# A change to a kernel

A Trainium2 kernel in raw Bass. Each change is traced through the code before it is run; then its result is given, and at the end why.

## The inputs

From the reference program:

~~~python
D_MODEL = 1024
BATCH = 1
SEQ = 256
DEPTH = 2
D_FF = 2816
A_HEADS = 8
A_KV_HEADS = 2
A_HEAD_DIM = 64
WINDOW = 128
A_BLOCK = 128
B_HEADS = 4
B_KEY_DIM = 128
B_VAL_DIM = 128
B_CHUNK = 64
C_HEADS = 16
C_Q_RANK = 256
C_KV_RANK = 256
C_NOPE = 64
C_ROPE = 32
C_V = 64
C_QBLOCK = 128
ROPE_THETA = 10000.0
LN_EPS = 1e-5
RMS_EPS = 1e-6
DEEPNORM_ALPHA = (2 * DEPTH) ** 0.25
DEEPNORM_BETA = (8 * DEPTH) ** -0.25
N_EVEN = (DEPTH + 1) // 2
N_ODD = DEPTH // 2
N_SUB = 3
A_Q_W = A_HEADS * A_HEAD_DIM
A_KV_W = A_KV_HEADS * A_HEAD_DIM
B_K_W = B_HEADS * B_KEY_DIM
B_V_W = B_HEADS * B_VAL_DIM
HYB_SPLITS = (A_Q_W, A_KV_W, A_KV_W, B_K_W, B_K_W, B_K_W, B_V_W, B_V_W)
HYB_IN = sum(HYB_SPLITS)
HYB_OUT = A_Q_W + B_V_W
MLA_DOWN = C_Q_RANK + C_KV_RANK + C_ROPE
F32 = jnp.float32
kernel_name = 'hybrid_swa_hgrn2_mla_macaron_deepnorm_adaln'
_drawn_inputs = setup_inputs
def setup_inputs(seed: int = 0) -> dict:
    key = jax.random.key(seed)
    ks = jax.random.split(key, 24)
    nrm = lambda k, shape, s: jax.random.normal(k, shape, F32) * s
    d = D_MODEL
    return {
        'x': nrm(ks[0], (BATCH, SEQ, d), 1.0),
        'c': nrm(ks[1], (BATCH, d), 1.0),
        'positions': jnp.broadcast_to(jnp.arange(SEQ, dtype=jnp.int32), (BATCH, SEQ)),
        'ada_w': nrm(ks[2], (DEPTH, d, N_SUB * 3 * d), 0.1 * d ** -0.5),
        'ada_b': nrm(ks[3], (DEPTH, N_SUB * 3 * d), 0.01),
        'ln_g': 1.0 + nrm(ks[4], (DEPTH, N_SUB, d), 0.01),
        'ln_b': nrm(ks[5], (DEPTH, N_SUB, d), 0.01),
        'ffn_w_gate': nrm(ks[6], (DEPTH, 2, d, D_FF), d ** -0.5),
        'ffn_w_up': nrm(ks[7], (DEPTH, 2, d, D_FF), d ** -0.5),
        'ffn_w_down': nrm(ks[8], (DEPTH, 2, D_FF, d), DEEPNORM_BETA * D_FF ** -0.5),
        'hyb_w_in': nrm(ks[9], (N_EVEN, d, HYB_IN), d ** -0.5),
        'hyb_w_out': nrm(ks[10], (N_EVEN, HYB_OUT, d), DEEPNORM_BETA * HYB_OUT ** -0.5),
        'attn_sink': nrm(ks[11], (N_EVEN, A_HEADS), 0.5),
        'hgrn_lb_logits': nrm(ks[12], (DEPTH + 1, B_K_W), 0.1),
        'hgrn_norm_w': 1.0 + nrm(ks[13], (N_EVEN, B_HEADS, B_VAL_DIM), 0.01),
        'mla_w_down': nrm(ks[14], (N_ODD, d, MLA_DOWN), d ** -0.5),
        'mla_q_norm': 1.0 + nrm(ks[15], (N_ODD, C_Q_RANK), 0.01),
        'mla_kv_norm': 1.0 + nrm(ks[16], (N_ODD, C_KV_RANK), 0.01),
        'mla_w_uq': nrm(ks[17], (N_ODD, C_Q_RANK, C_HEADS * (C_NOPE + C_ROPE)), C_Q_RANK ** -0.5),
        'mla_w_ukv': nrm(ks[18], (N_ODD, C_KV_RANK, C_HEADS * (C_NOPE + C_V)), C_KV_RANK ** -0.5),
        'mla_w_out': nrm(ks[19], (N_ODD, C_HEADS * C_V, d), DEEPNORM_BETA * (C_HEADS * C_V) ** -0.5),
    }
def setup_inputs(seed=0):
    import zlib
    import numpy as np
    out = dict(_drawn_inputs(seed))
    spreads = {}
    factors = {'ada_b': 6.899,
     'attn_sink': 8.0,
     'hgrn_lb_logits': 8.0,
     'hgrn_norm_w': 8.0,
     'mla_q_norm': 8.0,
     'mla_kv_norm': 8.0}
    for name, (base, spread) in spreads.items():
        noise = np.random.default_rng([zlib.crc32(name.encode()), seed]).standard_normal(out[name].shape)
        drawn = base * np.exp(spread * noise) if base else spread * noise
        out[name] = jnp.asarray(drawn.astype(out[name].dtype))
    for name, factor in factors.items():
        out[name] = (out[name] * factor).astype(out[name].dtype)
    return out
~~~

## The kernel

This version passes the check below. Parts that the changes do not touch are left out, as marked.

~~~python
import math
from contextlib import ExitStack
import numpy as np
import concourse.bass as bass
from concourse import mybir
F32 = mybir.dt.float32
F32R = mybir.dt.float32r
I32 = mybir.dt.int32
ALU = mybir.AluOpType
ACT = mybir.ActivationFunctionType
AX = mybir.AxisListType
P = 128
D = 1024
SEQ = 256
DFF = 2816
KD = D // P
NT = SEQ // P
CW = 256
NCH = DFF // CW
# ... lines 20 to 31 left out
def build(nc, A, out):
    subs = [("ffn", 0, 0), ("hyb", 0, 0), ("ffn", 0, 1), ("ffn", 1, 0), ("mla", 1, 0), ("ffn", 1, 1)]
    last_sub = len(subs) - 1
    n_slots = {"ffn": 3 * NCH, "hyb": 17, "mla": 15}
    base = [0]
# ... lines 37 to 39 left out
    ffn_units = [2 * NCH * sum(k == "ffn" for k, _, _ in subs[:s]) for s in range(len(subs) + 1)]
    with ExitStack() as ctx:
# ... lines 42 to 49 left out
        hT_hi = sb("hT_hi", [P, KD, SEQ], F32R)
        hT_lo = sb("hT_lo", [P, KD, SEQ], F32R)
        gate_row = sb("gate_row", [P, 3, D])
        fT_hi = sb("fT_hi", [P, NT, CW], F32R)
        fT_lo = sb("fT_lo", [P, NT, CW], F32R)
        arena = sb("arena", [P, 11264])
        ident = sb("ident", [P, P])
# ... lines 57 to 60 left out
        mod_G = sb("mod_G", [P, 6, KD])
        mod_B = sb("mod_B", [P, 6, KD])
# ... lines 63 to 69 left out
        scratch = arena[:, 3072:4096]
        acc_gate0 = arena[:, 10240:11264]
        acc = arena[:, 4096:7168]
        sg = arena[:, 7168:7680].rearrange("p (t n) -> p t n", t=NT)
        hid = arena[:, 7680:8192].rearrange("p (t n) -> p t n", t=NT)
# ... lines 75 to 126 left out
        banks = [ctx.enter_context(nc.psum_tensor(f"bank{i}", [P, 512], F32)) for i in range(8)]
        Y = [[banks[0], banks[1]], [banks[2], banks[3]]]
        G = [banks[4], banks[5]]
        T = [banks[6], banks[7]]
# ... lines 131 to 149 left out
        mods_ready = sem("mods_ready")
        gate_ready = sem("gate_ready")
        gu_done = sem("gu_done")
        silu_done = sem("silu_done")
        hid_ready = sem("hid_ready")
        hid_tr = sem("hid_tr")
        fT_hi_ready = sem("fT_hi_ready")
        fT_ready = sem("fT_ready")
# ... lines 158 to 162 left out
        n_tr = sem("n_tr")
        hf_act = sem("hf_act")
        hf_dve = sem("hf_dve")
        h_hi_ready = sem("h_hi_ready")
        h_ready = sem("h_ready")
# ... lines 168 to 231 left out
        for s, (kind, _, _) in enumerate(subs):
            if kind == "ffn":
                nxt = []
# ... lines 235 to 288 left out
        def mla_piece(stage, m):
            g, t = m
# ... lines 291 to 297 stand in the diff
        def slot_size(j):
            for s, (kind, _, _) in enumerate(subs):
                if kind == "mla" and base[s] <= j < base[s + 1]:
                    return mla_width(j - base[s])
# ... lines 302 to 313 left out
        FIRST = 2 * KD
        def first_piece(a):
            v, k = divmod(a, KD)
            return k, slice(v * D, (v + 1) * D), acc[:, v * D:(v + 1) * D] if v < 2 else acc_gate0
        def gate_base(s):
            return (2, 0)[s] if s < 2 else 2 * s
        class Count:
            def __init__(self, eng, s):
                self.eng, self.s, self.n = eng, s, 0
            def __call__(self, ins):
                ins.then_inc(self.s, 1)
# ... lines 325 to 330 stand in the diff
                with eng.Fori(0, 2) as i:
                    body(first, i, loop)
# ... lines 333 to 336 left out
        def _(sp):
            def load(j0, i, parts):
                if not (isinstance(i, int)) or j0 >= RAW:
# ... lines 340 to 365 left out
            sp.dma_start(cond[:, 0, :], A["c"][0].rearrange("(p k) -> p k", k=KD)).then_inc(cond_in, 16)
# ... lines 367 to 413 left out
            for t in range(NT):
                sp.wait_ge(x_ready, 2 * last_sub + t + 1)
# ... lines 416 to 418 left out
        def _(pool):
# ... lines 420 to 439 left out
            step(nc.gpsimd.memset(ident[:, :], 0.0))
            step.wait()
            nc.gpsimd.affine_select(out=ident[:, :], in_=ident[:, :], compare_op=ALU.not_equal, fill=1.0,
                                    base=0, pattern=[[-1, P]], channel_multiplier=1).then_inc(ident_ready, 1)
# ... lines 444 to 447 left out
                pool.dma_start(ln_nat[48 * v:48 * v + 48, :],
                               w.rearrange("l s (j p) -> (l s j) p", p=P)).then_inc(consts_in, 16)
# ... lines 450 to 456 stand in the diff
                pool.dma_start(ada_raw[:, a % ADA_RING, :], ada[0, :, k, cols]).then_inc(ada_full[a % ADA_RING], 16)
            def ln_tail(s):
                l, sub = divmod(s, N_SUB)
                if subs[s][0] == "hyb":
                    pool.wait_ge(ho_done, 8)
                elif subs[s][0] == "mla":
# ... lines 463 to 466 left out
                for t in range(NT):
# ... lines 468 to 471 left out
                    if s < last_sub:
                        pool.wait_ge(n_tr, 2 * (u + 3))
                    pool.wait_ge(ln_rows_in, 32 * (s + 1))
                    step(nc.gpsimd.tensor_tensor(x[:, t, :], x[:, t, :], ln_rows[:, 0, :], ALU.mult))
# ... lines 476 to 478 left out
            for s, (kind, _, _) in enumerate(subs):
                if kind == "ffn":
# ... lines 481 to 487 stand in the diff
                if kind == "hyb":
                    pool.wait_ge(y_ready, 2 * s)
# ... lines 490 to 493 left out
                    step(nc.gpsimd.affine_select(out=F, in_=F, compare_op=ALU.is_ge, fill=0.0, base=0,
                                                 pattern=[[1, P]], channel_multiplier=-1))
                    step(nc.gpsimd.affine_select(out=B, in_=B, compare_op=ALU.is_ge, fill=0.0, base=0,
# ... lines 497 to 600 left out
        def _(act):
            def split_hi(j0, i):
                if isinstance(i, int) and j0 >= ALL_SLOTS:
                    return
                act.wait_ge(raw_full[j0 % RAW], 32 * (j0 // RAW + 1 + RING // RAW * i))
                if j0 >= RING:
# ... lines 607 to 628 stand in the diff
                    act.wait_ge(o_att, m - 3)
                for a in range(2):
                    op = nc.scalar.activation(win_s[:, m % 2, a, :], win_s[:, m % 2, a, :], ACT.Exp,
                                              bias=neg_max[:, m % 2, a:a + 1], accum_out=den[:, m % 4, a:a + 1])
                op.then_inc(s_exp, 1)
            def gate_half(s, half, bank):
                w = 0.5 if subs[s][0] == "ffn" else 1.0
                act.wait_ge(ada_gate, gate_base(s) + 2 - half)
                nc.scalar.activation(gate_row[:, s % 3, half * 512:half * 512 + 512], bank[:, :], ACT.Copy,
                                     bias=w, scale=w).then_inc(gate_ready, 1)
            act.dma_start(x[:, 0, :], A["x"][0, 0:P, :]).then_inc(x_in[0], 16)
            act.wait_ge(cond_in, 16)
            nc.scalar.activation(cond[:, 1, :], cond[:, 0, :], ACT.Silu).then_inc(cond_ready, 1)
            act.wait_ge(acc_init, 1)
            act.dma_start(acc_gate0[0:1, :], A["ada_b"][0:1, 2 * D:3 * D]).then_inc(gate_bias, 16)
# ... lines 644 to 672 stand in the diff
                    ffn_walk(act, s, body)
# ... lines 674 to 680 stand in the diff
                        elif stage == "c":
                            t = m[1]
                            act.wait_ge(proj_done, P0 + t + 1)
                            nc.scalar.activation(c_tmp[:, t, :], banks[t][:, :], ACT.Square).then_inc(sq_ready, 1)
                        elif stage == "cT":
                            act.wait_ge(c_tr, m + 1)
                            for k in range(4):
                                op = nc.scalar.activation(c_tmp[:, m, k * P:(k + 1) * P], banks[6 + m][:, k * P:(k + 1) * P],
                                                          ACT.Copy, scale=norm_col[:, k:k + 1])
                            op.then_inc(c_mul, 1)
                            act.wait_ge(c_mul, m + 1)
                            nc.scalar.activation(hT_hi[:, 0:4, m * P:(m + 1) * P],
                                                 c_tmp[:, m, :].rearrange("p (k n) -> p k n", k=4), ACT.Copy)\
                                .then_inc(c_hi, 1)
                        elif stage == "uq":
# ... lines 696 to 699 left out
                            nc.scalar.activation(q_nat[:, t, :, :], banks[t][:, 0:384].rearrange("p (h n) -> p h n", h=4),
                                                 ACT.Copy, scale=MLA_SCALE).then_inc(proj_read, 1)
                        elif stage == "ukv":
# ... lines 703 to 706 left out
                            nc.scalar.activation(v_nat[:, g % 2, t, :].rearrange("p (h n) -> p h n", h=4), kv[:, :, 64:128],
                                                 ACT.Copy).then_inc(proj_read, 1)
                        elif stage == "S":
# ... lines 710 to 717 left out
                            for a in range(2):
                                op = nc.scalar.activation(mP[:, b, a, :], banks[2 + b][:, a * SEQ:(a + 1) * SEQ], ACT.Exp,
                                                          bias=neg_max[:, b, a:a + 1], accum_out=den[:, m % 4, a:a + 1])
                            op.then_inc(s_exp, 1)
                        elif stage == "V":
# ... lines 723 to 725 left out
                            for a in range(2):
                                h = 4 * g + 2 * p + a
                                op = nc.scalar.activation(m_o[:, t, h * 64:h * 64 + 64], banks[5][:, a * 64:a * 64 + 64],
                                                          ACT.Copy, scale=rden[:, m % 4, a:a + 1])
                            op.then_inc(o_att, 1)
                        elif stage == "owin":
                            for half in range(2):
                                bank = banks[(6, 7, 2, 3)[2 * m + half]]
                                act.wait_ge(o_tr, O0 + 2 * m + half + 1)
                                nc.scalar.activation(hT_hi[:, 4 * half:4 * half + 4, m * P:(m + 1) * P],
                                                     bank[:, :].rearrange("p (k n) -> p k n", k=4), ACT.Copy)\
                                    .then_inc(o_hi, 1)
                        for n in mla_split(stage, m):
                            split_hi(base[s] + n, 0)
# ... lines 740 to 748 stand in the diff
                            act.wait_ge(lb_pre, 1)
                            nc.scalar.activation(lb_logits, lb_logits, ACT.Exp).then_inc(lb_exp, 1)
                        elif stage == "proj":
                            g, t = m
                            act.wait_ge(proj_done, 2 * g + t + 1)
                            b = Y[0][t]
                            if g == 0:
                                kk = b[:, 0:128].rearrange("p (g n) -> p g n", g=2)
                                for c in range(2):
                                    nc.scalar.activation(k_dup[:, t, :, c * 64:c * 64 + 64], kk, ACT.Copy)
                                op = nc.scalar.activation(va[:, t, :], b[:, 128:256], ACT.Copy)
# ... lines 760 to 774 left out
                        elif stage == "qk":
                            act.wait_ge(lb_done, 1)
                            for n in range(2):
                                act.wait_ge(qk_tr, n + 1)
                                nc.scalar.activation(qT[:, 2 * n:2 * n + 2, :], G[n][:, :], ACT.Copy).then_inc(qk_act, 1)
                        elif stage == "S":
                            attention_exp(m)
                        elif stage == "P":
# ... lines 783 to 785 left out
                            nc.scalar.activation(win_pT[:, m % 2, :], banks[6][:, :], ACT.Copy).then_inc(pT_ready, 1)
# ... lines 787 to 826 left out
        def _(dve):
            step = Count(dve, dve_step)
            def split_lo(j0, i):
                if isinstance(i, int) and j0 >= ALL_SLOTS:
                    return
                dve.wait_ge(hi_ready, j0 + 1 + RING * i)
                n = slot_size(j0)
                nc.vector.tensor_tensor(w_lo[:, j0 % RING, 0:n], w_raw[:, j0 % RAW, 0:n],
                                        w_hi[:, j0 % RING, 0:n].bitcast(F32), ALU.subtract)\
                    .then_inc(lo_ready[j0 % RING], 1)
            def ada_piece(s, n0, i):
# ... lines 838 to 842 left out
                if a > 2:
                    dve.wait_ge(acc_step, a - 2 + 12 * i)
# ... lines 845 to 866 stand in the diff
                if s == 0:
                    nc.vector.scalar_tensor_tensor(out=mod_G[:, 0, :], in0=bank[:, 8:16], scalar=1.0,
                                                   in1=ln_col[:, 104:112], op0=ALU.add, op1=ALU.add)
                    nc.vector.tensor_tensor(mod_B[:, 0, :], bank[:, 0:8], ln_col[:, 96:104], ALU.add)\
                        .then_inc(mods_ready, 1)
                    return
                step(nc.vector.tensor_scalar(mod_1s[:, :], bank[:, 8:16], 1.0, None, ALU.add))
                step.wait()
                g, b = ln_col[:, (s - 1) * 8:s * 8], ln_col[:, 48 + (s - 1) * 8:48 + s * 8]
                nc.vector.tensor_tensor(mod_G[:, s, :], mod_1s[:, :], g, ALU.mult)
# ... lines 877 to 890 stand in the diff
                for half in range(2):
                    c = slice(half * 512, half * 512 + 512)
# ... lines 893 to 898 stand in the diff
                    step(nc.vector.bn_stats(stats[:, half, :], x[:, t, c]))
                step.wait()
                step(nc.vector.bn_aggr(mean_var[:, :], stats[:, :, :]))
                step.wait()
                nc.vector.tensor_scalar(var_eps[:, :], mean_var[:, 1:2], LN_EPS, None, ALU.add).then_inc(var_ready, 1)
                dve.wait_ge(rstd_ready, u + 1)
                nc.vector.tensor_scalar(x[:, t, :], x[:, t, :], mean_var[:, 0:1], rstd[:, 0:1],
                                        ALU.subtract, ALU.mult).then_inc(n_ready, 1)
            def hybrid(s):
# ... lines 908 to 915 stand in the diff
                        step.wait()
                        step(nc.vector.tensor_tensor(lb_tmp, lb_tmp, lb_logits[:, 2, :], ALU.max))
                        step.wait()
                        for v in range(3):
                            op = nc.vector.tensor_tensor(lb_logits[:, v, :], lb_logits[:, v, :], lb_tmp, ALU.subtract)
# ... lines 921 to 1018 left out
                    elif stage == "hnorm":
# ... lines 1020 to 1023 left out
                        nc.vector.tensor_scalar(ssq[:, 4 * m:4 * m + 4], ssq[:, 4 * m:4 * m + 4], 1.0 / P, RMS_EPS,
                                                ALU.mult, ALU.add).then_inc(ms_ready, 1)
                        dve.wait_ge(rms_ready, m + 1)
                        dve.wait_ge(gate_mul, m + 1)
                        for h in range(4):
                            c = slice(h * P, (h + 1) * P)
                            op = nc.vector.scalar_tensor_tensor(out=hq[:, m, c], in0=banks[2 + m][:, c],
                                                                scalar=rms[:, 4 * m + h:4 * m + h + 1],
                                                                in1=hg_gate[:, m, c], op0=ALU.mult, op1=ALU.mult)
                        op.then_inc(ho_ready, 1)
                        out_lo(2 + m, 4, banks[4 + m], m)
                    elif stage == "out" and m == (0, 1):
                        split_lo(base[s] + 19, 0)
            def mla(s):
# ... lines 1038 to 1044 stand in the diff
                                step(nc.vector.tensor_copy(turns[:, 0, t, 0:1], pos_col[:, t:t + 1]))
                            step.wait()
                            for t in range(NT):
                                for v in range(2):
                                    op = nc.vector.tensor_scalar(angle[:, v, t, :], freq[:, :], turns[:, 0, t, 0:1], None, ALU.mult)
                            step(op)
                            step.wait()
                            for v in range(2):
                                op = nc.vector.tensor_scalar(turns[:, v, :, :], angle[:, v, :, :], 0.5 / math.pi, (0.25, 0.0)[v],
                                                             ALU.mult, ALU.add)
# ... lines 1055 to 1087 left out
                    elif stage == "cT":
                        dve.wait_ge(c_hi, m + 1)
                        hi = hT_hi[:, 0:4, m * P:(m + 1) * P]
                        nc.vector.tensor_tensor(hT_lo[:, 0:4, m * P:(m + 1) * P],
                                                c_tmp[:, m, :].rearrange("p (k n) -> p k n", k=4), hi.bitcast(F32),
                                                ALU.subtract).then_inc(cT_ready, 1)
                    elif stage == "qkT":
                        for t in range(NT):
                            for n, dst in enumerate((mqT, mkT)):
                                bank = banks[(6, 7, 0, 1)[2 * t + n]]
# ... lines 1098 to 1122 left out
            def out_lo(n, k0, bank, t):
                dve.wait_ge(o_hi, n + 1)
                hi = hT_hi[:, k0:k0 + 4, t * P:(t + 1) * P]
                nc.vector.tensor_tensor(hT_lo[:, k0:k0 + 4, t * P:(t + 1) * P],
                                        bank[:, :].rearrange("p (k n) -> p k n", k=4), hi.bitcast(F32),
                                        ALU.subtract).then_inc(o_ready, 1)
            def first_step(a):
# ... lines 1130 to 1136 left out
                if k == 0 and a < FIRST:
                    nc.vector.tensor_scalar(part, ada_raw[:, a % ADA_RING, :], cond[:, 1, 0:1], None, ALU.mult)\
                        .then_inc(acc_step, 1)
                    return
                nc.vector.scalar_tensor_tensor(out=part, in0=ada_raw[:, a % ADA_RING, :], scalar=cond[:, 1, k:k + 1],
                                               in1=part, op0=ALU.mult, op1=ALU.add).then_inc(acc_step, 1)
# ... lines 1143 to 1146 left out
            dve.wait_ge(gate_bias, 16)
            dve.wait_ge(ln_col_tr, 1)
            nc.vector.tensor_copy(ln_col[:, :], G[1][:, 0:112]).then_inc(ln_col_ready, 1)
# ... lines 1150 to 1196 stand in the diff
            def ada_cols_of(s, bank):
                for v in range(2):
                    pe.wait_ge(acc_step, (s + 1) * PIECES if s > 0 else (v + 1) * KD)
                    for k in range(KD):
                        mm = nc.tensor.matmul(bank[:, v * KD + k:v * KD + k + 1],
# ... lines 1202 to 1204 left out
            def ada_gate_of(s, half, bank):
                part = (acc_gate0 if s == 0 else acc[:, 2 * D:3 * D])[:, half * 512:half * 512 + 512]
                mm = nc.tensor.matmul(bank[:, :], ones[:, :], part,
                                      start=True, stop=True)
                mm.then_inc(ada_gate, 1)
# ... lines 1210 to 1221 stand in the diff
                    mm.then_inc(before, 1)
                nc.tensor.matmul(dst, a_lo, b_hi, start=False, stop=False)
# ... lines 1224 to 1226 left out
            def out_project(s, n, t, slots, inputs):
                j0 = base[s] + slots + n
# ... lines 1229 to 1245 left out
            def mla(s):
                for stage, m in mla_plan():
                    if stage == "enter":
                        enter(s, m)
                    elif stage in M_SLOT:
                        g, t = m
                        piece = mla_piece(stage, m)
# ... lines 1253 to 1261 stand in the diff
                                pe.wait_ge(qk4_ready, 4 * g)
                            pe.wait_ge(proj_read, P0 + piece - (0 if g == 0 else 1))
                        elif stage == "ukv":
# ... lines 1265 to 1270 stand in the diff
                            w = slice(k % per * width, (k % per + 1) * width)
                            tok = slice(t * P, (t + 1) * P)
                            mm = product(bank[:, 0:width], hT_hi[:, k0 + k, tok], hT_lo[:, k0 + k, tok],
                                         w_hi[:, j0 % RING, w], w_lo[:, j0 % RING, w], k == 0, k == tiles - 1)
                            if t == 1 and k % per == per - 1 and k < tiles - 1:
# ... lines 1276 to 1280 left out
                    elif stage == "cT":
# ... lines 1282 to 1286 left out
                    elif stage == "qkT":
# ... lines 1288 to 1290 left out
                        for t in range(NT):
                            if t == 0 and m > 0:
                                pe.wait_ge(qk4_ready, 4 * m)
                            for n, src in enumerate((q_nat, k_nat)):
                                bank = banks[(6, 7, 0, 1)[2 * t + n]]
# ... lines 1296 to 1333 left out
                    elif stage == "owin":
                        pe.wait_ge(o_att, A0 + 16)
                        for half in range(2):
                            for k in range(4):
                                c = (4 * half + k) * P
                                mm = nc.tensor.transpose(banks[(6, 7, 2, 3)[2 * m + half]][:, k * P:(k + 1) * P],
                                                         m_o[:, m, c:c + P], ident[:, :])
# ... lines 1341 to 1343 left out
            def hybrid(s):
                for stage, m in hybrid_plan():
                    if stage == "enter":
                        enter(s, m)
# ... lines 1348 to 1359 stand in the diff
                            w = slice(k % per * width, (k % per + 1) * width)
                            tok = slice(t * P, (t + 1) * P)
                            mm = product(Y[0][t][:, 0:width], hT_hi[:, k, tok], hT_lo[:, k, tok],
                                         w_hi[:, j0 % RING, w], w_lo[:, j0 % RING, w], k == 0, k == KD - 1)
                            if t == 1 and k % per == per - 1 and k < KD - 1:
# ... lines 1365 to 1495 left out
            nc.tensor.transpose(G[1][:, 0:112], ln_nat[:, :], ident[0:112, 0:112]).then_inc(ln_col_tr, 1)
            pe.wait_ge(x_in[0], 16)
            enter(0, 0)
            ada_cols_of(0, T[1])
            pe.wait_ge(mods_ready, 1)
            pe.wait_ge(ln_col_ready, 1)
            pe.wait_ge(x_in[1], 16)
            enter(0, 1)
            for s, (kind, _, _) in enumerate(subs):
                if kind == "ffn":
                    plan = ada_plan[s]
                    def up(t, c0, i, ks):
# ... lines 1508 to 1518 stand in the diff
                            tok = slice(t * P, (t + 1) * P)
                            mm = product(G[t][:, :], hT_hi[:, k, tok], hT_lo[:, k, tok],
                                         w_hi[:, j0 % RING, w], w_lo[:, j0 % RING, w], k == 0, k == KD - 1)
                            if k == 3 and t == 1:
                                mm.then_inc(slot_used, 1)
                        if ks[-1] == KD - 1:
                            mm.then_inc(gu_done, 1)
                    def turn(t, c0, i, frees_slot=False):
                        pe.wait_ge(hid_ready, ffn_units[s] + 2 * c0 + 4 * i + t + 1)
                        for q in range(2):
                            mm = nc.tensor.transpose(T[t][:, q * P:(q + 1) * P], hid[:, t, q * P:(q + 1) * P],
                                                     ident[:, :])
                            if q == 0 and frees_slot:
                                mm.then_inc(slot_used, 1)
                        mm.then_inc(hid_tr, 1)
                    def down(t, c0, i, frees_slot=False):
                        j0 = base[s] + 3 * c0 + 2
                        pe.wait_ge(fT_ready, ffn_units[s] + 2 * c0 + 4 * i + t + 1)
                        if t == 0:
                            slot_wait(j0, i)
                        for half in range(2):
                            for q in range(2):
                                w = slice(q * D + half * 512, q * D + half * 512 + 512)
                                mm = product(Y[t][half][:, :], fT_hi[:, t, q * P:(q + 1) * P],
                                             fT_lo[:, t, q * P:(q + 1) * P], w_hi[:, j0 % RING, w],
                                             w_lo[:, j0 % RING, w], c0 == 0 and q == 0, c0 == NCH - 1 and q == 1,
                                             slot_used if frees_slot and half == 0 and q == 0 else None)
                        if c0 == NCH - 1:
                            mm.then_inc(y_ready, 1)
                            if t == 1:
                                pe.wait_ge(y_ready, 2 * s + 2)
                                pe.sem_inc(slot_used, 1)
                        elif t == 1:
                            mm.then_inc(slot_used, 1)
                    def body(c0, i, loop):
                        fin = None if loop is not None else fin_of(s, c0)
                        if fin is not None:
                            ada_cols_of(fin, T[1])
# ... lines 1557 to 1563 stand in the diff
                                ada_gate_of(fin, 0, T[0])
                                pe.wait_ge(mods_ready, fin + 1)
                            turn(1, c0, i)
                            if fin is not None:
                                pe.wait_ge(gate_ready, gate_base(fin) + 2)
                            if fin == 1:
                                ada_gate_of(0, 1, G[1])
                            up(0, c0 + 1, i, range(KD))
                            if fin == 1:
                                pe.wait_ge(gate_ready, 3)
                                ada_gate_of(0, 0, G[1])
# ... lines 1575 to 1577 left out
                        else:
                            up(1, c0, i, range(4))
                            down(0, c0, i)
                            if fin is not None:
                                ada_gate_of(fin, 0, T[0])
                                pe.wait_ge(mods_ready, fin + 1)
# ... lines 1584 to 1616 left out
~~~

## The check

Each version is built for the chip and then run in the instruction-level simulator with its race detector on. The run must end, and the outputs must be finite and agree with the reference within bounds. A version can fail by a data race, a semaphore race, a deadlock, NaN or inf, wrong values, a read of memory that it has not written, or a refusal by the build. The simulator fills memory that was never written with NaN and refuses most reads of bytes that still belong to an earlier tile.

## Change 1, to the kernel above

~~~diff
--- before.py
+++ after.py
@@ -291,7 +291,7 @@
             return {"c": 0, "kr": 2, "uq": 4 + 4 * g, "ukv": 6 + 4 * g}[stage] + t
         def mla_split(stage, m):
             g, t = m if isinstance(m, tuple) else (0, m)
-            return {("c", 0): [2], ("c", 1): [3, 4], ("kr", 1): [5], ("cT", 0): [6], ("cT", 1): [7], ("uq", 1): [8 + 2 * g],
+            return {("c", 0): [3], ("c", 1): [4], ("kr", 1): [5], ("cT", 0): [6], ("cT", 1): [7], ("uq", 1): [8 + 2 * g],
                     ("ukv", 1): [9 + 2 * g], ("owin", 0): [16]}.get((stage, t), [17] if (stage, m) == ("out", (0, 1)) else [])
         def mla_width(n):
             return 256 if n == 2 else (768, 1024)[(n + 1) % 2] if 3 <= n < MOUT else SLOT
@@ -325,6 +325,11 @@
                 self.n += 1
             def wait(self):
                 self.eng.wait_ge(self.s, self.n)
+        def entry_banks(s, t):
+            return Y[t] if subs[s][0] == "ffn" else (G[t], T[t])
+        def turned(k):
+            n = k // 4 * 2 + k % 2
+            return slice(n * P, (n + 1) * P)
         def ffn_walk(eng, s, body):
             body(0, 0, None)
             for first, loop in ((1, 0), (6, 1)):
@@ -450,7 +455,7 @@
             pool.dma_start(ln_nat[96:112, :], A["ada_b"][0, 0:2 * D].rearrange("(j p) -> j p", p=P))\
                 .then_inc(consts_in, 16)
             pool.dma_start(x[:, 1, :], A["x"][0, P:2 * P, :]).then_inc(x_in[1], 16)
-            pool.wait_ge(h_ready, 2)
+            pool.wait_ge(h_ready, 4)
             for a in range(FIRST, PIECES):
                 pool.wait_ge(acc_step, a - ADA_RING + 1)
                 k, cols, _ = first_piece(a)
@@ -481,7 +486,7 @@
                     for loop, nxt in enumerate(ada_plan[s]):
                         acc_start(nxt)
                         if loop == 0:
-                            pool.wait_ge(h_ready, 2 * s + 2)
+                            pool.wait_ge(h_ready, 4 * s + 4)
                         with pool.Fori(0, 2) as i:
                             for n in range(12):
                                 ada_piece(nxt, n, i)
@@ -607,22 +612,26 @@
                     act.wait_ge(slot_used, j0 - RING + 1 + RING * i)
                 n = slot_size(j0)
                 nc.scalar.activation(w_hi[:, j0 % RING, 0:n], w_raw[:, j0 % RAW, 0:n], ACT.Copy).then_inc(hi_ready, 1)
-            def enter(s, tiles):
-                for t in tiles:
-                    u = 2 * s + t
-                    act.wait_ge(n_tr, 2 * u + 1)
-                    if t == 0:
-                        act.wait_ge(mods_ready, s + 1)
-                    if u > 0:
-                        act.wait_ge(h_ready, u)
-                    for k in range(4):
-                        mm = nc.scalar.activation(scratch[:, k * P:(k + 1) * P], G[t][:, k * P:(k + 1) * P],
-                                                  ACT.Identity, bias=mod_B[:, s, k:k + 1], scale=mod_G[:, s, k:k + 1])
+            def enter(s, t, between=None):
+                u = 2 * s + t
+                act.wait_ge(n_tr, 2 * u + 1)
+                if t == 0:
+                    act.wait_ge(mods_ready, s + 1)
+                if u > 0:
+                    act.wait_ge(h_ready, 2 * u)
+                for half in range(2):
+                    for k in (4 * half, 4 * half + 1):
+                        c = turned(k)
+                        mm = nc.scalar.activation(scratch[:, k * P:(k + 1) * P], entry_banks(s, t)[0][:, c], ACT.Identity,
+                                                  bias=mod_B[:, s, k:k + 1], scale=mod_G[:, s, k:k + 1])
                     mm.then_inc(hf_act, 1)
-                    act.wait_ge(hf_act, u + 1)
-                    act.wait_ge(hf_dve, u + 1)
-                    nc.scalar.activation(hT_hi[:, :, t * P:(t + 1) * P],
-                                         scratch.rearrange("p (k n) -> p k n", k=KD), ACT.Copy).then_inc(h_hi_ready, 1)
+                    act.wait_ge(hf_act, 2 * u + half + 1)
+                    act.wait_ge(hf_dve, 2 * u + half + 1)
+                    nc.scalar.activation(hT_hi[:, 4 * half:4 * half + 4, t * P:(t + 1) * P],
+                                         scratch[:, half * 512:half * 512 + 512].rearrange("p (k n) -> p k n", k=4),
+                                         ACT.Copy).then_inc(h_hi_ready, 1)
+                    if half == 0 and between is not None:
+                        between()
             def attention_exp(m):
                 act.wait_ge(s_max, m + 1)
                 if m >= 4:
@@ -644,29 +653,38 @@
             split_hi(0, 0)
             for s, (kind, _, _) in enumerate(subs):
                 if kind == "ffn":
-                    for t in range(NT):
-                        enter(s, (t,))
-                        if s == 0:
-                            split_hi(t + 1, 0)
-                    if s > 0 and subs[s - 1][0] == "ffn":
-                        split_hi(base[s] + 2, 0)
+                    def silu(t, u):
+                        act.wait_ge(gu_done, u + 1)
+                        nc.scalar.activation(sg[:, t, :], G[t][:, 0:CW], ACT.Silu).then_inc(silu_done, 1)
+                    def take_hi(t, u):
+                        act.wait_ge(hid_tr, u + 1)
+                        nc.scalar.activation(fT_hi[:, t, :], T[t][:, 0:CW], ACT.Copy).then_inc(fT_hi_ready, 1)
+                    enter(s, 0)
+                    if s == 0:
+                        split_hi(1, 0)
+                        split_hi(2, 0)
+                    silu(0, ffn_units[s])
+                    enter(s, 1, lambda: take_hi(0, ffn_units[s]))
                     def body(c0, i, loop):
                         u = ffn_units[s] + 2 * c0 + 4 * i
                         nxt = base[s] + 3 * (c0 + 1)
                         fin = None if loop is not None else fin_of(s, c0)
                         for t in range(NT):
-                            act.wait_ge(gu_done, u + t + 1)
-                            nc.scalar.activation(sg[:, t, :], G[t][:, 0:CW], ACT.Silu).then_inc(silu_done, 1)
+                            ahead = t == 0 and c0 == 0
+                            if not ahead:
+                                silu(t, u + t)
                             if t == 1 and fin is not None:
                                 gate_half(fin, 0, T[0])
                             if t == 0 or c0 < NCH - 1:
                                 split_hi(nxt + 2 * t, i)
-                            act.wait_ge(hid_tr, u + t + 1)
-                            nc.scalar.activation(fT_hi[:, t, :], T[t][:, 0:CW], ACT.Copy).then_inc(fT_hi_ready, 1)
+                            if not ahead:
+                                take_hi(t, u + t)
                             if t == 0:
                                 if fin is not None:
                                     gate_half(fin, 1, G[0])
                                 split_hi(nxt + 1, i)
+                                if c0 == NCH - 1:
+                                    split_hi(nxt + 2, i)
                             elif fin == 1:
                                 gate_half(0, 1, G[1])
                                 gate_half(0, 0, G[1])
@@ -674,7 +692,7 @@
                 if kind == "mla":
                     for stage, m in mla_plan():
                         if stage == "enter":
-                            enter(s, (m,))
+                            enter(s, m)
                             if m == 1:
                                 act.wait_ge(angle_ready, 1)
                                 nc.scalar.activation(rot[:, :, :, :], angle[:, :, :, :], ACT.Sin).then_inc(rot_ready, 1)
@@ -740,9 +758,7 @@
                 if kind == "hyb":
                     for stage, m in hybrid_plan():
                         if stage == "enter":
-                            enter(s, (m,))
-                            if m == 1:
-                                split_hi(base[s] + 2, 0)
+                            enter(s, m)
                         elif stage == "lb":
                             act.wait_ge(diff_ready, 2)
                             nc.scalar.activation(dist[:, :, :], dist[:, :, :].bitcast(I32), ACT.Abs).then_inc(dist_abs, 1)
@@ -845,22 +861,26 @@
                 nc.vector.scalar_tensor_tensor(out=acc[:, v * D:(v + 1) * D], in0=ada_raw[:, a % ADA_RING, :],
                                                scalar=cond[:, 1, bass.ds(k + 4 * i, 1)], in1=acc[:, v * D:(v + 1) * D],
                                                op0=ALU.mult, op1=ALU.add).then_inc(acc_step, 1)
-            def enter(s, tiles):
-                for t in tiles:
-                    u = 2 * s + t
-                    dve.wait_ge(n_tr, 2 * u + 2)
-                    if u > 0:
-                        dve.wait_ge(h_ready, u)
-                    if t == 0:
-                        dve.wait_ge(mods_ready, s + 1)
-                    for k in range(4, 8):
-                        op = nc.vector.tensor_scalar(scratch[:, k * P:(k + 1) * P], T[t][:, (k - 4) * P:(k - 3) * P],
+            def enter(s, t, between=None):
+                u = 2 * s + t
+                dve.wait_ge(n_tr, 2 * u + 2)
+                if u > 0:
+                    dve.wait_ge(h_ready, 2 * u)
+                if t == 0:
+                    dve.wait_ge(mods_ready, s + 1)
+                for half in range(2):
+                    for k in (4 * half + 2, 4 * half + 3):
+                        op = nc.vector.tensor_scalar(scratch[:, k * P:(k + 1) * P], entry_banks(s, t)[1][:, turned(k)],
                                                      mod_G[:, s, k:k + 1], mod_B[:, s, k:k + 1], ALU.mult, ALU.add)
                     op.then_inc(hf_dve, 1)
-                    dve.wait_ge(h_hi_ready, u + 1)
-                    nc.vector.tensor_tensor(hT_lo[:, :, t * P:(t + 1) * P],
-                                            scratch.rearrange("p (k n) -> p k n", k=KD),
-                                            hT_hi[:, :, t * P:(t + 1) * P].bitcast(F32), ALU.subtract)\
+                if between is not None:
+                    between()
+                for half in range(2):
+                    dve.wait_ge(h_hi_ready, 2 * u + half + 1)
+                    ks = slice(4 * half, 4 * half + 4)
+                    nc.vector.tensor_tensor(hT_lo[:, ks, t * P:(t + 1) * P],
+                                            scratch[:, half * 512:half * 512 + 512].rearrange("p (k n) -> p k n", k=4),
+                                            hT_hi[:, ks, t * P:(t + 1) * P].bitcast(F32), ALU.subtract)\
                         .then_inc(h_ready, 1)
             def mods(s, bank):
                 dve.wait_ge(ada_cols, s + 1)
@@ -877,14 +897,14 @@
                 step(nc.vector.tensor_tensor(mod_B[:, s, :], mod_1s[:, :], b, ALU.mult))
                 step.wait()
                 nc.vector.tensor_tensor(mod_B[:, s, :], mod_B[:, s, :], bank[:, 0:8], ALU.add).then_inc(mods_ready, 1)
-            def norm(s, t):
+            def residual(s, t):
                 u = 2 * s + t
                 dve.wait_ge(y_ready, u + 1)
                 if t == 0:
                     dve.wait_ge(gate_ready, max(gate_base(s) + 2, 4))
                 if s > 0:
                     dve.wait_ge(x_ready, 2 * (s - 1) + t + 1)
-                dve.wait_ge(h_ready, 2 * s + 2 + (t == 1 and s < last_sub))
+                dve.wait_ge(h_ready, 2 * (2 * s + 2 + (t == 1 and s < last_sub)))
                 for half in range(2):
                     c = slice(half * 512, half * 512 + 512)
                     step(nc.vector.tensor_tensor(scratch[:, c], Y[t][half][:, :], gate_row[:, s % 3, c], ALU.mult))
@@ -893,6 +913,8 @@
                     dve.wait_ge(dve_step, step.n - 1)
                     step(nc.vector.scalar_tensor_tensor(out=x[:, t, c], in0=x[:, t, c], scalar=ALPHA,
                                                         in1=scratch[:, c], op0=ALU.mult, op1=ALU.add))
+            def norm(s, t):
+                u = 2 * s + t
                 for half in range(2):
                     c = slice(half * 512, half * 512 + 512)
                     dve.wait_ge(dve_step, step.n - 1)
@@ -908,8 +930,7 @@
                 for stage, m in hybrid_plan():
                     if stage == "enter":
                         if m == 1:
-                            enter(s, (1,))
-                            split_lo(base[s] + 2, 0)
+                            enter(s, 1)
                     elif stage == "lb":
                         dve.wait_ge(mix_in, 80)
                         step(nc.vector.tensor_tensor(lb_tmp, lb_logits[:, 0, :], lb_logits[:, 1, :], ALU.max))
@@ -1038,7 +1059,7 @@
                 for stage, m in mla_plan():
                     if stage == "enter":
                         if m == 1:
-                            enter(s, (1,))
+                            enter(s, 1)
                             dve.wait_ge(mla_in, 48)
                             dve.wait_ge(freq_ready, 1)
                             for t in range(NT):
@@ -1150,47 +1171,61 @@
             dve.wait_ge(ln_col_ready, 1)
             mods(0, T[1])
             split_lo(0, 0)
-            enter(0, (0,))
+            enter(0, 0)
             split_lo(1, 0)
+            split_lo(2, 0)
             for s, (kind, _, _) in enumerate(subs):
                 if kind == "ffn":
-                    enter(s, (1,))
-                    if s == 0 or subs[s - 1][0] == "ffn":
-                        split_lo(base[s] + 2, 0)
                     plan = ada_plan[s]
+                    def hidden(t, u):
+                        dve.wait_ge(silu_done, u + 1)
+                        nc.vector.tensor_tensor(hid[:, t, :], sg[:, t, :], G[t][:, CW:2 * CW], ALU.mult)\
+                            .then_inc(hid_ready, 1)
+                    def take_lo(t, u):
+                        dve.wait_ge(fT_hi_ready, u + 1)
+                        nc.vector.tensor_tensor(fT_lo[:, t, :], T[t][:, 0:CW], fT_hi[:, t, :].bitcast(F32),
+                                                ALU.subtract).then_inc(fT_ready, 1)
+                    hidden(0, ffn_units[s])
+                    enter(s, 1, lambda: take_lo(0, ffn_units[s]))
                     def body(c0, i, loop):
                         u = ffn_units[s] + 2 * c0 + 4 * i
                         nxt = base[s] + 3 * (c0 + 1)
                         for t in range(NT):
-                            dve.wait_ge(silu_done, u + t + 1)
-                            nc.vector.tensor_tensor(hid[:, t, :], sg[:, t, :], G[t][:, CW:2 * CW], ALU.mult)\
-                                .then_inc(hid_ready, 1)
+                            ahead = t == 0 and c0 == 0
+                            if not ahead:
+                                hidden(t, u + t)
                             if loop is not None and loop < len(plan):
                                 for n in range((0, 2)[t], (2, 4)[t]):
                                     ada_piece(plan[loop], 6 * ((c0 - 1) % 5) + n, i)
                             if t == 0 or c0 < NCH - 1:
                                 split_lo(nxt + 2 * t, i)
-                            dve.wait_ge(fT_hi_ready, u + t + 1)
-                            nc.vector.tensor_tensor(fT_lo[:, t, :], T[t][:, 0:CW], fT_hi[:, t, :].bitcast(F32),
-                                                    ALU.subtract).then_inc(fT_ready, 1)
+                            if not ahead:
+                                take_lo(t, u + t)
                             if s == 0 and c0 == 0:
                                 for a in range(FIRST, FIRST + 2) if t == 0 else range(FIRST + 2, PIECES):
                                     first_step(a)
                             if t == 0:
                                 split_lo(nxt + 1, i)
+                                if c0 == NCH - 1:
+                                    split_lo(nxt + 2, i)
                                 if loop is None and fin_of(s, c0) is not None:
                                     mods(fin_of(s, c0), T[1])
+                                if c0 == NCH - 1:
+                                    residual(s, 0)
                             if loop is not None and loop < len(plan) and t == 1:
                                 for n in range(4, 6):
                                     ada_piece(plan[loop], 6 * ((c0 - 1) % 5) + n, i)
                     ffn_walk(dve, s, body)
                 if kind == "hyb":
                     hybrid(s)
+                    residual(s, 0)
                 if kind == "mla":
                     mla(s)
+                    residual(s, 0)
                 norm(s, 0)
                 if s < last_sub:
-                    enter(s + 1, (0,))
+                    enter(s + 1, 0)
+                residual(s, 1)
                 norm(s, 1)
         @block.tensor
         def _(pe):
@@ -1210,12 +1245,10 @@
             def enter(s, t):
                 if s > 0:
                     pe.wait_ge(n_ready, 2 * (s - 1) + t + 1)
-                for k in range(KD):
-                    bank = (G, T)[k // 4][t]
-                    mm = nc.tensor.transpose(bank[:, (k % 4) * P:(k % 4 + 1) * P], x[:, t, k * P:(k + 1) * P],
-                                             ident[:, :])
-                    if k % 4 == 3:
-                        mm.then_inc(n_tr, 1)
+                for bank, ks in zip(entry_banks(s, t), ((0, 1, 4, 5), (2, 3, 6, 7))):
+                    for k in ks:
+                        mm = nc.tensor.transpose(bank[:, turned(k)], x[:, t, k * P:(k + 1) * P], ident[:, :])
+                    mm.then_inc(n_tr, 1)
             def product(dst, a_hi, a_lo, b_hi, b_lo, start, stop, before=None):
                 mm = nc.tensor.matmul(dst, a_hi, b_hi, start=start, stop=False)
                 if before is not None:
@@ -1253,9 +1286,7 @@
                         width, tiles = {"c": (512, KD), "kr": (32, KD), "uq": (384, 2), "ukv": (512, 2)}[stage]
                         k0 = 2 if stage == "ukv" else 0
                         bank = banks[t + (2 if stage == "kr" else 0)]
-                        if stage == "c":
-                            pe.wait_ge(h_ready, 2 * s + t + 1)
-                        elif stage == "uq":
+                        if stage == "uq":
                             if g == 0:
                                 pe.wait_ge(cT_ready, t + 1)
                             else:
@@ -1265,6 +1296,8 @@
                             pe.wait_ge(proj_read, P0 + piece - 1)
                         per = min(tiles, SLOT // width)
                         for k in range(tiles):
+                            if stage == "c" and k % 4 == 0:
+                                pe.wait_ge(h_ready, 2 * (2 * s + t) + k // 4 + 1)
                             j0 = base[s] + M_SLOT[stage] + 2 * g + k // per
                             if t == 0 and k % per == 0:
                                 slot_wait(j0, 0)
@@ -1348,12 +1381,12 @@
                     elif stage == "proj":
                         g, t = m
                         width = HG[g][1]
-                        if g == 0:
-                            pe.wait_ge(h_ready, 2 * s + t + 1)
-                        else:
+                        if g > 0:
                             pe.wait_ge(proj_read, 2 * g + t - 1)
                         per = SLOT // width
                         for k in range(KD):
+                            if g == 0 and k % 4 == 0:
+                                pe.wait_ge(h_ready, 2 * (2 * s + t) + k // 4 + 1)
                             j0 = base[s] + HG_SLOT[g] + k // per
                             if t == 0 and k % per == 0:
                                 slot_wait(j0, 0)
@@ -1508,11 +1541,11 @@
                         u = ffn_units[s] + 2 * c0 + 4 * i + t
                         for k in ks:
                             j0 = base[s] + 3 * c0 + k // 4
-                            if k == 0:
-                                if c0 == 0 and isinstance(i, int):
-                                    pe.wait_ge(h_ready, 2 * s + t + 1)
-                                else:
-                                    pe.wait_ge(hid_ready, u - 1)
+                            if c0 == 0:
+                                if k % 4 == 0:
+                                    pe.wait_ge(h_ready, 2 * (2 * s + t) + k // 4 + 1)
+                            elif k == 0:
+                                pe.wait_ge(hid_ready, u - 1)
                             if k % 4 == 0 and t == 0:
                                 slot_wait(j0, i)
                             w = slice((k % 4) * 512, (k % 4 + 1) * 512)
@@ -1557,7 +1590,13 @@
                         turn(0, c0, i)
                         if fin is not None:
                             ada_gate_of(fin, 1, G[0])
-                        if c0 < NCH - 1:
+                        if c0 == 0:
+                            down(0, c0, i)
+                            up(1, c0, i, range(KD))
+                            turn(1, c0, i, frees_slot=True)
+                            up(0, c0 + 1, i, range(KD))
+                            down(1, c0, i)
+                        elif c0 < NCH - 1:
                             up(1, c0, i, range(KD))
                             down(0, c0, i, frees_slot=True)
                             if fin is not None:
~~~

### Trace

1. The diff in order.
 - `mla_split`: slot 2 dropped, slot 3 moved.
 - `entry_banks`, `turned`: new PSUM places for the entry transposes.
 - Pool: `h_ready` thresholds doubled.
 - ACT `enter`: two halves, `between`, new counts on `hf_act`, `hf_dve`, `h_hi_ready`.
 - ACT ffn: `silu(0)`, `take_hi(0)` ahead of and inside `enter(s, 1)`; `split_hi(nxt + 2)` at the last chunk.
 - ACT mla/hyb: call form, slot 2 split removed.
 - DVE `enter`: halves. `norm` cut into `residual` and `norm`, with `residual(s, 0)` inside the last ffn chunk.
 - DVE ffn: `hidden(0)`, `take_lo(0)` ahead.
 - PE `enter`: new banks and order. mla, hyb and `up`: waits per half.
 - PE chunk 0: `down(0)` before `up(1)`, and `turn(1, frees_slot=True)`.

2. Bank layout. For k = 0,1,4,5 `turned` gives columns 0,1,2,3; for 2,3,6,7 it gives 0,1,2,3 again. PE fills the first bank with (0,1,4,5) and the second with (2,3,6,7). ACT reads `4*half, 4*half+1` from bank [0], DVE reads `4*half+2, +3` from bank [1]. These match, each bank is 512 columns, and `n_tr` still rises twice per tile. ACT waits `2*u+1`, DVE `2*u+2`. The two readers never share a bank; the Trainium skill (PSUM page) makes that the condition for no collision.

3. Entry counts. Each tile raises `hf_act`, `hf_dve`, `h_hi_ready` and `h_ready` by two. For s=0, t=0: thresholds 1, 2. For s=2, t=1, u=5: 11, 12, after `h_ready` ≥ 10. DVE writes all four of its blocks before any subtraction, so ACT's wait `hf_dve` ≥ 11 is met. ACT's own blocks are covered by the `hf_act` wait. While DVE subtracts half 0, ACT writes scratch blocks 4 and 5, which are disjoint. PE waits `2*(2*s+t)+k//4+1`: 11 before k=0, 12 before k=4. Exact for `up`, `c` and `proj`.

4. Could the Y banks hold live data when ffn entry transposes overwrite them? Tile t goes to Y[t] only after `n_ready` of the preceding sublayer's tile t, raised by `norm` after `residual` has read Y[t] and its scratch product was consumed under `dve_step` waits. In the other direction, `down(0, 0)` overwrites Y[0] after `up(0, 0)` has waited `h_ready` for both halves. `down(1, 0)` follows `up(1, 0)`, which waits 4s+4. Both directions are ordered.

5. Could `between` form a cycle? ACT: `enter(s,0)`, `silu(0)`, half 0 of tile 1, `take_hi(0)`, half 1. DVE: `hidden(0)`, both scratch halves, `take_lo(0)`, both subtractions. PE `turn(0)` needs only `hidden(0)`; `take_hi(0)` needs `turn(0)`; `take_lo(0)` needs `fT_hi_ready`. Half 1 on ACT needs `hf_dve` 2u+2, raised before `take_lo`. PE's `up(1, 0)` stands after `down(0, 0)`, which needs only `take_lo(0)` and slot 2. No cycle. For s=0 the printed `enter(0, 1)` precedes the walk; for later ffn sublayers the PE entry calls are left out.

6. Is slot 2 split before `down(0, 0)` wants it? At s=0, ACT and DVE split 0, 1, 2 before tile 1. After hyb, the printed `split_lo(base[s] + 19, 0)` is next-base+2 (17 slots), and mla's [17] is likewise 15+2. After an ffn, the new `nxt + 2` at c0=10 supplies it. Next sublayers hyb and mla get it there too, and their old split of 2 is removed in both queues, so `hi_ready` stays in slot order. For mla, DVE's use of `mla_split` is left out.

7. Is that new split safe in the ring? Bodies repeat by two chunks, six slots, and counts use `RING * i`, so RING is 6. Slot b+35 waits `slot_used` ≥ b+30. Chunk 9 raises it to b+28 in `up(1)`, b+29 in `down(0)`, b+30 at the end of `down(1)`, the last reader of slot b+29. Those increments precede chunk 10's remaining work on PE, so ACT can be blocked there only for a finite time. In the last ffn the index reaches `ALL_SLOTS` and returns. The SP load order is left out, and nothing printed makes the load of b+35 wait for chunk 10.

8. Slot releases in chunk 0: `up(1, 0)` at k=3 gives +1 for slot 0. `turn(1)`'s first transpose gives +1 after all of `up(1, 0)`, hence after slot 1's last read. `down(1, 0)` ends with +1 for slot 2. The Trainium skill (TensorE page) states that matmuls complete in program order, so neither increment is early. `up(0, 1)` needs slots 3 and 4, split in ACT's body before `silu(1)`, with thresholds b-2 and b-1, already met.

9. Reused chunk buffers. `up(0, 1)` waits `hid_ready` units+1, i.e. `hidden(0, 0)` has read G[0] and sg[0]. hid[0] is rewritten after `gu_done` of `up(0, 1)`, behind `turn(0)`. fT[0] is rewritten after `turn(0, 1)`, behind `down(0, 0)`. fT[1] is rewritten behind `down(1, 0)`. Writing sg[0] early in the arena after hyb or mla follows `h_ready`, which DVE raises after its `out_lo` work has waited for the output transposes.

10. Does `residual(s, 0)` at c0=10 wait for something DVE itself owes? It wants `y_ready` 2s+1, from `down(0, 10)`, which needs `fT_ready` just raised by `take_lo(0)`. The preceding `up(1, 10, range(4))` needs `hidden(1, 9)`, done. PE's column work needs `mods_ready` only after `down(0)`, and `mods` runs before the residual anyway. `gate_ready` for s=0 is max(4,4)=4: the `fin == 1` case lies in a chunk before 10 and gives 2+2. For s=2 the value is 6 and for s=3 it is 8, from earlier walks by the in-order plan. The exact `ada_plan` is left out. `x_ready` 2(s-1)+1 comes from the Pool tail of s-1, needing only transposes of tile 0 in s.

11. Scratch around the residual: it waits `h_ready` 4s+4, so both tiles' entry reads have completed. `residual(s, 1)` waits 4s+6, raised by `enter(s+1, 0)`. In the last sublayer it waits 4s+4, and `norm(s, 0)`'s full step waits have retired the earlier scratch reads. Between `residual(s, 0)` and `norm(s, 0)` no `step` is issued, so `step.n - 1` still names the first half's x update, and the next pass names the second.

12. First sublayer banks: T[1] holds the ada columns and G[1] the transposed ln rows. PE still waits `mods_ready` and `ln_col_ready` before tile 1, and both banks are next written later than before. Pool's `h_ready` 4 and 4s+4 equal the old 2 and 2s+2 in doubled units.

13. Weighing: no printed line yields a race, cycle or wrong index. The riskiest new access is the early `residual(s, 0)` read of Y[0] and its scratch write, closed by `y_ready` u+1 and `h_ready` 4s+4. What remains is an unseen SP or Pool order that could stall at the new last-chunk waits. The forecast is a pass.

Verdict before the run: it passes the check (chance of passing: 83 in 100).

### Result

The version passed the check.

## Why change 1 passed

A near version failed with a data race:

~~~text
PsumBankConflict: PSUM bank conflict (core 0): PE WRITE(bank4) and the earlier Activation READ(bank4) both use PSUM bank 4, partitions 0-31, and nothing orders them: the earlier instruction is Activation instruction #9 and engine PE is only synchronized with Activation instructions through #7.
Prior Instruction I-1942 : ACT Activation out=[dt.float32@arena_set+3712:[[11264, 128], [1, 128]]] in=[dt.float32@bank4_set+384:[[512, 128], [1, 128]], dt.float32@mod_B_set+5:[[48, 128], [1, 1]], dt.float32@mod_G_set+5:[[48, 128], [1, 1]], 0] func=ActivationFunctionType.Identity  update:S[hf_act]++1
[cut]
~~~

From that version to this one:

~~~diff
--- before.py
+++ after.py
@@ -326,4 +326,6 @@
             def wait(self):
                 self.eng.wait_ge(self.s, self.n)
+        def entry_banks(s, t):
+            return Y[t] if subs[s][0] == "ffn" else (G[t], T[t])
         def turned(k):
             n = k // 4 * 2 + k % 2
@@ -621,5 +623,5 @@
                     for k in (4 * half, 4 * half + 1):
                         c = turned(k)
-                        mm = nc.scalar.activation(scratch[:, k * P:(k + 1) * P], G[t][:, c], ACT.Identity,
+                        mm = nc.scalar.activation(scratch[:, k * P:(k + 1) * P], entry_banks(s, t)[0][:, c], ACT.Identity,
                                                   bias=mod_B[:, s, k:k + 1], scale=mod_G[:, s, k:k + 1])
                     mm.then_inc(hf_act, 1)
@@ -869,5 +871,5 @@
                 for half in range(2):
                     for k in (4 * half + 2, 4 * half + 3):
-                        op = nc.vector.tensor_scalar(scratch[:, k * P:(k + 1) * P], T[t][:, turned(k)],
+                        op = nc.vector.tensor_scalar(scratch[:, k * P:(k + 1) * P], entry_banks(s, t)[1][:, turned(k)],
                                                      mod_G[:, s, k:k + 1], mod_B[:, s, k:k + 1], ALU.mult, ALU.add)
                     op.then_inc(hf_dve, 1)
@@ -1244,5 +1246,5 @@
                 if s > 0:
                     pe.wait_ge(n_ready, 2 * (s - 1) + t + 1)
-                for bank, ks in ((G[t], (0, 1, 4, 5)), (T[t], (2, 3, 6, 7))):
+                for bank, ks in zip(entry_banks(s, t), ((0, 1, 4, 5), (2, 3, 6, 7))):
                     for k in ks:
                         mm = nc.tensor.transpose(bank[:, turned(k)], x[:, t, k * P:(k + 1) * P], ident[:, :])
~~~

The split `h_ready` lets PE start a tile at `pe.wait_ge(h_ready, 2 * (2 * s + t) + k // 4 + 1)` once half 0 of `hT` is ready. ACT may then still be reading half 1 from its transposed bank; DVE has read both halves before the subtraction that raises `h_ready`. `up` writes `G[t]`, so with only this wait `G[t]` must not hold the entry transposes that ACT reads.

`entry_banks` returns `Y[t]` for an ffn, banks 0 to 3. `down(t, ...)` is the first writer of `Y[t]` and follows all of `up(t, ...)`, whose k=4 wait reaches 2 for s=0, t=0. That count implies all of ACT's and DVE's reads. For hyb and mla the banks stay `(G[t], T[t])`, but the first projections write banks 0 and 1 (`c`, `proj`).

The near version read `G[t][:, c]`. Its message names an ACT read of bank4 at +384 with `mod_B_set+5` and scratch +3712 (3072+640): s=0, k=5, half 1 of tile 0. PE was synchronized only through #7 while the read is #9. The PE writer is printed only as bank4; likely it is `up(0, 0)`, released by `h_ready` 1. In the kernel before the change, `G` was safe because `up` waited for the whole tile.

The rule is the message's; the PSUM page states the same for one bank and quadrant.

On a chip. No chip run of this version is shown, and a pass in the simulator leaves that open.

The trace in hindsight. The forecast was right. The deciding facts are in steps 3 and 4: PE waits once per half, and `down(0, 0)` overwrites `Y[0]` only after `up(0, 0)` has waited for both halves. The trace closed that for `Y` but never asked what `up` would overwrite in `G` after the first half's wait, which is why `entry_banks` exists; step 2 compared only the two readers. Step 13 put the main risk at `residual(s, 0)` instead. Steps 5, 6, 7 and 10 leaned on left-out PE entry calls, DVE's mla split, the SP load order and `ada_plan`; the pass settles those for the simulator.

To carry over. When one wait for a whole tile is split into a wait per half, list what the released engine writes next and check that no other engine still reads the second half from that PSUM bank.
